# A change to a kernel

A Trainium2 kernel in raw Bass. Each change is traced through the code before it is run; then its result is given, and at the end why.

## The inputs

From the reference program:

~~~python
D_MODEL = 1024
BATCH = 1
SEQ = 512
DEPTH = 1
SB_HEADS = 16
SB_HEAD_DIM = 64
SB_WIDTH = SB_HEADS * SB_HEAD_DIM
RET_HEADS = 4
RET_QK_DIM = 256
RET_V_DIM = 2 * RET_QK_DIM
RET_QK_WIDTH = RET_HEADS * RET_QK_DIM
RET_V_WIDTH = RET_HEADS * RET_V_DIM
N_BRANCH = 2
BLOCK = 128
D_FF = -(-8 * D_MODEL // (3 * 256)) * 256
ROPE_BASE = 10000.0
EPS = 1e-6
N_MOD = 6
IN_SPLITS = (SB_WIDTH, 2 * SB_WIDTH, 3 * SB_WIDTH,
             3 * SB_WIDTH + RET_QK_WIDTH,
             3 * SB_WIDTH + 2 * RET_QK_WIDTH,
             3 * SB_WIDTH + 2 * RET_QK_WIDTH + RET_V_WIDTH,
             3 * SB_WIDTH + 2 * RET_QK_WIDTH + 2 * RET_V_WIDTH)
IN_WIDTH = 3 * SB_WIDTH + 2 * RET_QK_WIDTH + 2 * RET_V_WIDTH + N_BRANCH * D_MODEL
CHUNK = 64
D_MIX = D_MODEL
A_HEADS = 8
A_HEAD_DIM = 64
A_WIDTH = A_HEADS * A_HEAD_DIM
IDX_HEADS = 8
IDX_DIM = 32
TOPK_MAX = 256
B_HEADS = 4
B_KEY_DIM = 64
B_VAL_DIM = 128
B_WIDTH = B_HEADS * B_VAL_DIM
B_KEY_WIDTH = B_HEADS * B_KEY_DIM
def setup_inputs(seed=0):
    out = dict(first_inputs(seed))
    for name, value in second_inputs(seed + 1).items():
        if name != "x":
            out[name + "_2"] = value
    return out
def setup_inputs(seed=0):
    import zlib
    import numpy as np
    out = dict(_drawn_inputs(seed))
    spreads = {}
    factors = {'g_norm1': 2.819,
     'b_branch': 8.0,
     'g_norm2': 2.822,
     'b_gate_2': 8.0,
     'gla_norm_2': 6.794,
     'rel_bias_2': 3.732,
     'norm_ffn_2': 3.945,
     'norm_final_2': 2.834}
    for name, (base, spread) in spreads.items():
        noise = np.random.default_rng([zlib.crc32(name.encode()), seed]).standard_normal(out[name].shape)
        drawn = base * np.exp(spread * noise) if base else spread * noise
        out[name] = jnp.asarray(drawn.astype(out[name].dtype))
    for name, factor in factors.items():
        out[name] = (out[name] * factor).astype(out[name].dtype)
    return out
~~~

## The kernel

This version passes the check below. Parts that the changes do not touch are left out, as marked.

~~~python
import math
from contextlib import ExitStack
import numpy as np
import concourse.bass as bass
from concourse import mybir
F32 = mybir.dt.float32
F32R = mybir.dt.float32r
ALU = mybir.AluOpType
ACTF = mybir.ActivationFunctionType
AX = mybir.AxisListType
P = 128
S = 512
D = 1024
KT = D // P
# ... lines 15 to 22 left out
NROWS = 118
# ... lines 24 to 52 left out
class Queue:
    def __init__(self, name):
        self.name, self.ops, self.n, self.seen = name, [], 0, {}
    def put(self, fn, *after, count=True):
        need = {}
        for sem, value in flat(after):
            if self.seen.get(sem, 0) < value:
                need[sem] = max(need.get(sem, 0), value)
        self.seen.update(need)
        self.n += count
        self.ops.append((need, fn, self.name if count else None, 1))
        return (self.name, self.n) if count else None
    def last(self):
# ... lines 66 to 78 left out
        self.items, self.users, self.at, self.busy = items, [[] for _ in items], 0, [False] * len(items)
    def free(self):
        return not all(self.busy)
    def take(self):
        while all(self.busy):
            Ring.more()
        while self.busy[self.at % len(self.items)]:
            self.at += 1
        i = self.at % len(self.items)
        self.at += 1
        self.busy[i] = True
        return i, self.items[i], self.users[i]
    def give(self, i, *tokens):
        assert self.busy[i]
        self.busy[i] = False
        self.users[i] = list(tokens)
def program(nc, a, out, scratch):
    pe, dve, act, pool, sp = (Queue(n) for n in ("pe", "dve", "act", "pool", "sp"))
    dma_count = {}
    def dma(q, sem, fn, *after):
        need = {}
        for s_, v in flat(after):
            if q.seen.get(s_, 0) < v:
                need[s_] = max(need.get(s_, 0), v)
        q.seen.update(need)
        dma_count[sem] = dma_count.get(sem, 0) + 16
        q.ops.append((need, fn, sem, 16))
        return (sem, dma_count[sem])
    def fence():
        return [q.last() for q in (pe, dve, act, pool)]
    base = ExitStack()
    def sb(name, shape, dt=F32, ctx=base):
        return ctx.enter_context(nc.sbuf_tensor(name, shape, dt))
    V, A_, G, T_ = nc.vector, nc.scalar, nc.gpsimd, nc.tensor
    with base:
        bank = [base.enter_context(nc.psum_tensor(f"bank{i}", [P, S], F32)) for i in range(8)]
        GB, ZB, CB, OB = Ring(bank[0:3]), Ring(bank[3:5]), Ring(bank[5:7]), Ring(bank[7:8])
        STG = Ring([sb(f"stg{i}", [P, 2048]) for i in range(3)])
        WH = [sb(f"wh{i}", [P, 1024], F32R) for i in range(3)]
        WL = [sb(f"wl{i}", [P, 1024], F32R) for i in range(3)]
        WU = Ring(list(zip(WH, WL)))
        TMP = Ring([sb(f"tmp{i}", [P, S]) for i in range(8)])
        ident = sb("ident", [P, P])
        matf = sb("matf", [P, 4, P])
        matr = sb("matr", [P, 3, P], F32R)
        col = sb("col", [P, NROWS])
        mod = sb("mod", [P, 48])
        small = sb("small", [P, 320])
        XR = sb("XR", [P, KT, S])
        hH = sb("hH", [P, KT, S], F32R)
        hL = sb("hL", [P, KT, S], F32R)
        SQ = sb("SQ", [P, S])
        scol = [0]
        def cell(n):
# ... lines 133 to 143 stand in the diff
        z, zb, u = ZB.take()
        t = pe.put(lambda: T_.transpose(zb[:, 0:NROWS], rows[0:NROWS, 0:P], ident[0:NROWS, 0:NROWS]), t_rows, t_mats)
        t_col = dve.put(lambda: V.tensor_copy(col[:, :], zb[:, 0:NROWS]), t)
        ZB.give(z, t_col)
        TMP.give(i_rows, t)
        def C(name, k):
            j = ROWS[name][0] + k
            return col[:, j:j + 1]
        pair = sb("pair", [P, KT, 2])
        t_pair = dve.put(lambda: V.memset(pair[:, :, 0:1], 1.0))
        t_pair = [t_pair, dve.put(lambda: V.tensor_tensor(pair[:, :, 1], col[:, 88:96], col[:, 88:96], ALU.mult), t_col)]
        cact = cell(8)
        t_cact = act.put(lambda: A_.activation(cact, col[:, 0:8], ACTF.Silu), t_col)
        e6 = cell(1)
        t_eps = dve.put(lambda: V.memset(e6, EPS))
        blocks, jobs = [], []
        def wblock(src, kn, cols):
            blocks.append({"src": src, "kn": kn, "cols": cols, "loaded": False})
            return len(blocks) - 1
        def wcols(w, c0, cols=256, k0=0, kn=8):
            v = w[0] if len(w.shape) == 3 else w
            v = v.rearrange("(k p) c -> p k c", p=P)
            return wblock([(0, v[:, k0:k0 + kn, c0:c0 + cols])], kn, cols)
        def load(b):
            if b >= len(blocks) or blocks[b]["loaded"]:
                return
            blk = blocks[b]
            blk["loaded"] = True
            i, st, users = STG.take()
            view = st[:, 0:blk["kn"] * blk["cols"]].rearrange("p (k c) -> p k c", k=blk["kn"])
            toks = []
            for c0, src in blk["src"]:
                n = src.shape[2]
                toks.append(dma(sp, f"d_w{i}_{len(toks)}", lambda c0=c0, n=n, src=src: nc.sync.dma_start(view[:, :, c0:c0 + n], src), users))
            blk.update(slot=i, view=view, tok=toks, uses=[])
        def done_with(b, tok, last):
            blocks[b]["uses"].append(tok)
            if last:
                STG.give(blocks[b]["slot"], *blocks[b]["uses"])
        leng = [pool]
        def job(b, half, fn, by="c", last=None, raw=False):
            jobs.append({"b": b, "half": half, "fn": fn, "by": by, "raw": raw, "last": (half == 1) if last is None else last, "leng": leng[0]})
        def prep(j):
            b = j["b"]
            load(b)
            for n in (b + 1, b + 2):
                if n < len(blocks) and not blocks[n]["loaded"] and STG.free():
                    load(n)
            if j["raw"]:
                j["raw"](j)
                return
            blk = blocks[b]
            i, (wh, wl), users = WU.take()
            kn, cols = blk["kn"], blk["cols"]
            if j["by"] == "c":
                w = cols // 2 if cols > 128 else cols
                src = blk["view"][:, :, j["half"] * w:(j["half"] + 1) * w]
                kk, ww = kn, w
            else:
                kk, ww = min(2, kn - 2 * j["half"]), cols
                src = blk["view"][:, 2 * j["half"]:2 * j["half"] + kk, :]
            h = wh[:, 0:kk * ww].rearrange("p (k c) -> p k c", k=kk)
            lo = wl[:, 0:kk * ww].rearrange("p (k c) -> p k c", k=kk)
            th = act.put(lambda: A_.activation(h, src, ACTF.Copy), blk["tok"], users)
            if j["leng"] is pool:
                tl = pool.put(lambda: G.tensor_tensor(lo, src, h, ALU.subtract), th, users)
            else:
                tl = dve.put(lambda: V.tensor_tensor(lo, src, h, ALU.subtract), th, users)
            done_with(b, tl, j["last"])
            j.update(slot=i, h=h, l=lo, tok=[th, tl])
        def gemm(ps, w, xs, first, last, w0=0, x0=0, n=None, c0=0, after=()):
            tok = None
            for k in range(n):
                wh, wl = w["h"][:, w0 + k, c0:c0 + P], w["l"][:, w0 + k, c0:c0 + P]
                xh, xl = xs["h"](x0 + k), xs["l"](x0 + k)
                dep = [w["tok"], xs["tok"][x0 + k], after]
                pe.put(lambda wh=wh, xh=xh, k=k: T_.matmul(ps, wh, xh, start=(first and k == 0), stop=False), dep, count=False)
                pe.put(lambda wh=wh, xl=xl: T_.matmul(ps, wh, xl, start=False, stop=False), count=False)
                end = k == n - 1
                tok = pe.put(lambda wl=wl, xh=xh, st=(last and k == n - 1): T_.matmul(ps, wl, xh, start=False, stop=st), count=end)
                slot()
            return tok
        def acts(H, L, n):
            return {"h": lambda k: H[:, k, :], "l": lambda k: L[:, k, :], "H": H, "L": L, "tok": [None] * n}
        def split(src, x, k, tok, eh=act, el=dve, free=()):
            H, L = x["h"](k), x["l"](k)
            if eh is act:
                th = act.put(lambda: A_.activation(H, src, ACTF.Copy), tok, free)
            else:
                th = dve.put(lambda: V.tensor_copy(H, src), tok, free)
            if el is dve:
                tl = dve.put(lambda: V.tensor_tensor(L, src, H, ALU.subtract), tok, th, free)
            else:
                tl = pool.put(lambda: G.tensor_tensor(L, src, H, ALU.subtract), tok, th, free)
            x["tok"][k] = [th, tl]
            return tl
        fore = []
        def more():
            if later:
                flush()
# ... lines 244 to 255 left out
        rate = [0.0, 0.0]
        side = []
        def slot():
            if side and next(side[0], True):
                side.pop(0)
            rate[1] += rate[0]
            while rate[1] >= 1:
                rate[1] -= 1
                advance()
        later = []
        def due():
            for x in list(later):
                if x[0] <= 0:
                    later.remove(x)
                    x[1]()
                else:
                    x[0] -= 1
        def flush():
            while later:
                later.pop(0)[1]()
        def need(key):
            while key not in hold:
                more()
            return hold[key]
        def finish():
            flush()
            n = 0
# ... lines 283 to 289 stand in the diff
            return todo, steps
        plan = []
        def stage(steps=0):
            for j in jobs:
                plan.append(("job", j, steps))
            jobs.clear()
        def do(fn):
            plan.append(("do", fn, 0))
        h = acts(hH, hL, KT)
        hold = {}
        def ada_steps(j):
            blk = blocks[j["b"]]
# ... lines 302 to 314 stand in the diff
                for _ in j["steps"]:
                    pass
# ... lines 317 to 364 stand in the diff
        masks = sb("masks", [P, 3, S], ctx=phs)
        def load_masks():
            hold["mask"] = dma(pool, "d_mask", lambda: G.dma_start(masks[:, :, :], a["k_masks"][:, :, :]), fence())
        do(load_masks)
        osH = sb("osH", [P, KT, S], F32R, ctx=phs)
        osL = sb("osL", [P, KT, S], F32R, ctx=phs)
        QT = Ring([sb(f"q{i}", [P, S], ctx=phs) for i in range(3)])
        KTi = Ring([sb(f"k{i}", [P, S], ctx=phs) for i in range(3)])
        VT = Ring([sb(f"v{i}", [P, S], ctx=phs) for i in range(3)])
        ZS = Ring([sb(f"zs{i}", [P, S], ctx=phs) for i in range(5)])
        SPR = Ring([(sb(f"sph{i}", [P, S], F32R, ctx=phs), sb(f"spl{i}", [P, S], F32R, ctx=phs)) for i in range(5)])
        osb = acts(osH, osL, KT)
        phs_first = [None]
        def evac_fm(ring, scale, psg, tok, eng=None, alias=()):
            i, dst, users = ring.take()
            if eng is act:
                t = act.put(lambda: A_.activation(dst[:, :], psg[:, :], ACTF.Copy, scale=scale), tok, users, alias)
            else:
                t = dve.put(lambda: V.tensor_scalar(dst[:, :], psg[:, :], scale, None, ALU.mult), tok, users, alias)
            return i, dst, t
        def to_tokens(src, dst, tok, free, eng=dve, rows_=P):
            z, zb, users = ZB.take()
            for i in range(4):
                t = pe.put(lambda i=i: T_.transpose(zb[:, i * P:i * P + rows_], src[0:rows_, i * P:(i + 1) * P], ident[0:rows_, 0:rows_]),
                           tok, users, count=(i == 3))
            zv = zb[:, :].rearrange("p (i c) -> p i c", i=4)[:, :, 0:rows_]
            if eng is dve:
                t2 = dve.put(lambda: V.tensor_copy(dst, zv), t, free)
            else:
                t2 = act.put(lambda: A_.activation(dst, zv, ACTF.Copy), t, free)
            ZB.give(z, t2)
            return t, t2
        PATS = [(2, [(0, 2, 0), (1, 2, 256)]), (1, [(0, 1, 0), (0, 3, 384)]), (1, [(1, 1, 0), (1, 3, 384)]),
                (0, [(0, 0, 0)]), (0, [(1, 0, 0)])]
        def both_tables():
            act.put(lambda: A_.preload_act_table_set("natural_log_exp_and_others"), count=False)
        def attend_pair(p, q, k):
            if p == 0:
                both_tables()
            (qi, qt, tq), (ki, kt, tk) = q, k
            zs, sps = {}, {}
            where = {}
            def softplus(n):
                zi, zt, t2, jt, tt = zs[n]
# ... lines 409 to 415 stand in the diff
                z, zb, users = ZB.take()
                t = None
                for (hh, j, off) in secs:
                    w = S - P * j
                    where[hh, j] = (n, off)
                    t = pe.put(lambda hh=hh, j=j, off=off, w=w, zb=zb: T_.matmul(
                        zb[:, off:off + w], kt[64 * hh:64 * hh + 64, j * P:(j + 1) * P], qt[64 * hh:64 * hh + 64, j * P:S],
                        start=True, stop=True), tq, tk, users, t if m == 2 else None)
                zi, zt, us = ZS.take()
                t1 = dve.put(lambda zt=zt, zb=zb, m=m: V.scalar_tensor_tensor(zt[:, :], zb[:, :], 0.125, masks[:, m, :], ALU.mult, ALU.add), t, us, hold["mask"])
                ZB.give(z, t1)
                jt, tt, us = TMP.take()
                t2 = act.put(lambda tt=tt, zt=zt: A_.activation(tt[:, :], zt[:, :], ACTF.Abs), t1, us)
                t2 = act.put(lambda tt=tt: A_.activation(tt[:, :], tt[:, :], ACTF.Exp, scale=-1.0), t2)
                t2 = act.put(lambda tt=tt: A_.activation(tt[:, :], tt[:, :], ACTF.Ln, bias=1.0), t2)
                zs[n] = (zi, zt, t2, jt, tt)
                yield
                if n > 1:
                    softplus(n - 2)
                yield
            softplus(len(PATS) - 2)
            yield
            softplus(len(PATS) - 1)
            yield
            yield
            tqk = pe.last()
            pend = []
            for n, (m, secs) in enumerate(PATS):
                c, cb, users = CB.take()
                for (hh, j, off) in secs:
                    w = S - P * j
                    ops = []
                    for jj in range(j, 4):
                        nn, o2 = where[hh, jj]
                        w2 = S - P * jj
                        for half in (1, 2):
                            ops.append((TRI if jj == j else NEG1, sps[nn][half][:, o2:o2 + w2], off + w - w2, w2, sps[nn][3]))
                    for e, (mat, mov, o3, w2, td) in enumerate(ops):
                        t = pe.put(lambda mat=mat, mov=mov, o3=o3, w2=w2, e=e, ne=len(ops), cb=cb: T_.matmul(
                            cb[:, o3:o3 + w2], mat, mov, start=(e == 0), stop=(e == ne - 1)), td, t_mr, users, count=(e == len(ops) - 1))
                zi, zt = zs[n][:2]
                t1 = dve.put(lambda zt=zt, cb=cb: V.tensor_tensor(zt[:, :], cb[:, :], zt[:, :], ALU.add), t)
                CB.give(c, t1)
# ... lines 459 to 462 left out
            for n in sps:
                SPR.give(sps[n][0], pe.last())
# ... lines 465 to 469 left out
            for hh in range(2):
                for j in range(4):
                    n, off = where[hh, j]
                    w = S - P * j
                    t = pe.put(lambda hh=hh, j=j, n=n, off=off, w=w: T_.matmul(
# ... lines 475 to 485 left out
            tl = split(tt[:, :], osb, p, t1, eh=act, el=pool)
            TMP.give(jt, tl)
            yield
        pairs = {}
        def sb_job(kind, p):
            def fn(j):
                g, gb, users = GB.take()
                t = gemm(gb[:, :], j, h, True, True, n=KT, after=users)
                WU.give(j["slot"], t)
                if kind == "q":
                    pairs[p, "q"] = evac_fm(QT, 1.0, gb, t, act)
                    GB.give(g, pairs[p, "q"][2])
                elif kind == "k":
                    pairs[p, "k"] = evac_fm(KTi, 1.0, gb, t, act)
                    GB.give(g, pairs[p, "k"][2])
                else:
                    jt, tt, us = TMP.take()
                    t1 = act.put(lambda: A_.activation(tt[:, :], gb[:, :], ACTF.Copy), t, us)
                    GB.give(g, t1)
# ... lines 505 to 509 left out
                    later.append([1, turn])
                    fore.append(attend_pair(p, pairs[p, "q"], pairs[p, "k"]))
# ... lines 512 to 514 left out
        for p2 in range(4):
            bs = [wcols(w_in, base_ + p2 * 256) for base_ in ()]
            for kind, b0 in (("q", 0), ("k", 1024), ("v", 2048)):
                b = wcols(w_in, b0 + p2 * 256)
                job(b, 0, sb_job(kind, 2 * p2))
                job(b, 1, sb_job(kind, 2 * p2 + 1))
                if ada_left:
                    f0 = ada_left.pop(0)
                    job(wcols(a["w_ada"], f0 * P), 0, ada_job(f0), last=True, raw=ada_prep)
            stage(1)
        O_RQ, O_RK, O_RV, O_RG, O_BR = 3072, 4096, 5120, 7168, 9216
        def gate_sb(f):
            def fn(j):
                g, gb, users = GB.take()
                t = gemm(gb[:, :], j, h, True, True, n=KT, after=users)
                WU.give(j["slot"], t)
                t1 = act.put(lambda: A_.activation(XR[:, f, :], gb[:, :], ACTF.Sigmoid, bias=C("b_branch", f)), t)
                GB.give(g, t1)
# ... lines 533 to 537 left out
        for f2 in range(4):
            b = wcols(w_in, O_BR + f2 * 256)
            job(b, 0, gate_sb(2 * f2))
            job(b, 1, gate_sb(2 * f2 + 1))
            if ada_left:
                f0 = ada_left.pop(0)
                job(wcols(a["w_ada"], f0 * P), 0, ada_job(f0), last=True, raw=ada_prep)
        stage(1.0)
        do(finish)
        def proj_sb(f):
            def fn(j):
                g, gb, users = GB.take()
                t = gemm(gb[:, :], j, osb, True, True, n=KT, after=users)
                WU.give(j["slot"], t)
                t1 = dve.put(lambda: V.tensor_tensor(XR[:, f, :], gb[:, :], XR[:, f, :], ALU.mult), t, xr_tok[f])
                GB.give(g, t1)
                xr_tok[f] = t1
            return fn
        for f2 in range(4):
            b = wcols(a["w_proj_sb"], f2 * 256)
            job(b, 0, proj_sb(2 * f2))
            job(b, 1, proj_sb(2 * f2 + 1))
        stage()
# ... lines 561 to 563 left out
        do(new_phase)
# ... lines 565 to 568 left out
        def load_decay():
            hold["rot"] = dma(pool, "d_rot", lambda: G.dma_start(cosr[:, :, :], a["k_rot"][:, :, :]), alias[0])
            hold["dec"] = dma(pool, "d_dec", lambda: G.dma_start(decay[:, :, :], a["k_decay"][:, :, :]), alias[0])
        do(load_decay)
        RG = Ring([sb("rg0", [P, 4, S], ctx=phr)])
        ACC = sb("ACC", [P, KT, S], ctx=phr)
# ... lines 575 to 578 left out
        RQ = Ring([sb(f"rq{i}", [P, 2, S], ctx=phv) for i in range(2)])
        RK = Ring([sb(f"rk{i}", [P, 2, S], ctx=phv) for i in range(2)])
        RV = Ring([sb(f"rv{i}", [P, 4, S], ctx=phv) for i in range(2)])
# ... lines 582 to 584 left out
        def rot_job(what, hh, half, pair_={}):
            def fn(j):
                g, gb, users = GB.take()
                t = gemm(gb[:, :], j, h, True, True, n=KT, after=users)
# ... lines 589 to 592 left out
                g0, gb0, t0 = pair_["a"]
                i, dst, us = (RQ if what == "q" else RK).take()
                parts = []
                reads0, reads1 = [], []
                for o in range(2):
                    jt, ta, u1 = TMP.take()
                    r0 = dve.put(lambda ta=ta, o=o: V.tensor_tensor(ta[:, :], gb0[:, :], cosr[:, o, :], ALU.mult), t0, hold["rot"], u1)
                    jt2, tb, u2 = TMP.take()
                    r1 = dve.put(lambda tb=tb, o=o: V.tensor_tensor(tb[:, :], gb[:, :], cosr[:, 1 - o, :], ALU.mult), t, u2)
                    tt = pool.put(lambda ta=ta, tb=tb, o=o: G.tensor_tensor(dst[:, o, :], ta[:, :], tb[:, :], ALU.subtract if o == 0 else ALU.add), r0, r1, us, alias[0])
                    TMP.give(jt, tt)
                    TMP.give(jt2, tt)
                    parts.append(tt)
                GB.give(g0, r0)
                GB.give(g, r1)
                hd[hh, what] = (i, dst, parts)
            return fn
        def rv_job(hh, d):
            def fn(j):
                g, gb, users = GB.take()
                t = gemm(gb[:, :], j, h, True, True, n=KT, after=users)
                WU.give(j["slot"], t)
                jt, tt, us = TMP.take()
                t1 = act.put(lambda: A_.activation(tt[:, :], gb[:, :], ACTF.Copy), t, us)
                GB.give(g, t1)
                if d == 0:
                    i, dst, u2 = RV.take()
                    hd[hh, "v"] = (i, dst, [], list(flat([u2, alias[0]])))
                i, dst, toks, fr = hd[hh, "v"]
                def turn():
                    t2, t3 = to_tokens(tt, dst[:, :, d * P:(d + 1) * P], t1, fr, eng=act)
                    TMP.give(jt, t2)
                    toks.append(t3)
                later.append([1, turn])
                if hh == 3 and d == 3:
                    fore.append(retain(hh))
            return fn
        def rg_job(hh, d):
            def fn(j):
                g, gb, users = GB.take()
                t = gemm(gb[:, :], j, h, True, True, n=KT, after=users)
                WU.give(j["slot"], t)
                if d == 0:
                    i, dst, u2 = RG.take()
                    hd[hh, "g"] = (i, dst, [], list(flat([u2, alias[0]])))
                i, dst, toks, fr = hd[hh, "g"]
                t1 = act.put(lambda: A_.activation(dst[:, d, :], gb[:, :], ACTF.Silu), t, fr)
                GB.give(g, t1)
                toks.append(t1)
                if d == 3 and hh < 3:
                    fore.append(retain(hh))
            return fn
        RPAT = [[(0, 0)], [(1, 0), (3, 384)], [(2, 0)]]
        def rsqrt_rows(sq, tok, n, pause=0):
            o, ob, users = OB.take()
            for i in range(4):
                t = pe.put(lambda i=i: T_.matmul(ob[:, i:i + 1], sq[:, i * P:(i + 1) * P], ONEC, start=True, stop=True), tok, users, t_mats, count=(i == 3))
# ... lines 650 to 657 left out
        def spread_steps(o, ob, sums, tok, n, extra=None, pause=0):
            act.put(lambda: A_.preload_act_table(ACTF.Sqrt), count=False)
            ci, (v, w), cu = rcell.take()
            if extra is None:
                t1 = act.put(lambda: A_.activation(v, sums, ACTF.Sqrt, bias=e6, scale=1.0 / n), tok, t_eps, cu)
            else:
                t1 = dve.put(lambda: V.scalar_tensor_tensor(w, sums, 1.0 / n, extra[0], ALU.mult, ALU.add), tok, extra[1], cu)
# ... lines 665 to 667 left out
            for i in range(4):
                t3 = dve.put(lambda i=i: V.tensor_scalar(tt[:, i * P:(i + 1) * P], ident[:, :], w[:, i:i + 1], None, ALU.mult), t2, us, t_mats)
            for _ in range(pause):
                yield
            for i in range(4):
                t4 = pe.put(lambda i=i: T_.matmul(ob[:, i * P:(i + 1) * P], ONES, tt[:, i * P:(i + 1) * P], start=True, stop=True), t3, t1, count=(i == 3))
            TMP.give(jt, t4)
            rcell.give(ci, t3)
            return o, ob, t4
# ... lines 677 to 679 left out
        def retain(hh):
# ... lines 681 to 685 left out
            for n, secs in enumerate(RPAT):
                z, zb, users = ZB.take()
                for (j, off) in secs:
                    w = S - P * j
                    for kk in range(2):
                        t = pe.put(lambda j=j, off=off, w=w, kk=kk, zb=zb: T_.matmul(
                            zb[:, off:off + w], k[:, kk, j * P:(j + 1) * P], q[:, kk, j * P:S], start=(kk == 0), stop=(kk == 1)),
                            tq, tk, users, count=(kk == 1))
                jt, tt, us = TMP.take()
                for (j, off) in secs:
                    w = S - P * j
                    t1 = dve.put(lambda tt=tt, zb=zb, off=off, w=w: V.tensor_tensor(tt[:, off:off + w], zb[:, off:off + w], decay[:, hh, 0:w], ALU.mult), t, us, hold["dec"])
                    sc[j] = (tt, off, t1)
                ZB.give(z, t1)
                held.append(jt)
# ... lines 701 to 705 left out
            for d in range(4):
                c, cb, users = CB.take()
                for j in range(4):
                    tt, off, ts = sc[j]
                    w = S - P * j
                    t = pe.put(lambda tt=tt, off=off, j=j, w=w, d=d, cb=cb: T_.matmul(
                        cb[:, j * P:S], v[:, j, d * P:(d + 1) * P], tt[:, off:off + w], start=(j == 0), stop=(j == 3)),
                        ts, tv, users, count=(j == 3))
                jt, tt, us = TMP.take()
                t1 = act.put(lambda tt=tt, cb=cb: A_.activation(tt[:, :], cb[:, :], ACTF.Square), t, us)
                t2 = dve.put(lambda d=d, cb=cb: V.tensor_tensor(g[:, d, :], cb[:, :], g[:, d, :], ALU.mult), t, tg, t1)
                CB.give(c, t1, t2)
                if d == 0:
                    t3 = dve.put(lambda tt=tt: V.tensor_copy(SQ[:, :], tt[:, :]), t1, SQU[0])
                else:
                    t3 = pool.put(lambda tt=tt: G.tensor_tensor(SQ[:, :], SQ[:, :], tt[:, :], ALU.add), t1, t3)
# ... lines 722 to 733 left out
            for d in range(4):
                t4 = dve.put(lambda d=d: V.tensor_tensor(g[:, d, :], g[:, d, :], rsb[:, :], ALU.mult), t)
                tl = split(g[:, d, :], orx, d, t4, eh=act, el=dve, free=[or_free[0], alias[0]])
                yield
            OB.give(o, t4)
            RG.give(gi, tl, orx["tok"])
            hold["or", hh] = True
        def pret_job(hh, f):
            def fn(j):
                if f == 0:
                    need(("or", hh))
                for e in range(2):
                    ff = f + e
                    g, gb, users = GB.take()
                    t = gemm(gb[:, :], j, orx, True, True, n=4, c0=e * P, after=users)
                    if hh == 0:
                        t1 = act.put(lambda ff=ff, gb=gb: A_.activation(ACC[:, ff, :], gb[:, :], ACTF.Copy), t, alias[0])
                    else:
                        t1 = dve.put(lambda ff=ff, gb=gb: V.tensor_tensor(ACC[:, ff, :], gb[:, :], ACC[:, ff, :], ALU.add), t, acc_tok[ff])
                    GB.give(g, t1)
# ... lines 754 to 759 left out
        def pret_jobs(hh):
            for c in range(2):
                b = wcols(a["w_proj_ret"], c * 512, cols=512, k0=4 * hh, kn=4)
                job(b, 0, pret_job(hh, 4 * c))
                job(b, 1, pret_job(hh, 4 * c + 2))
        def qk_jobs(hh):
            for what, o0 in (("q", O_RQ), ("k", O_RK)):
                b = wcols(w_in, o0 + hh * 256)
                job(b, 0, rot_job(what, hh, 0))
                job(b, 1, rot_job(what, hh, 1))
        def v_jobs(hh):
            for dd in range(2):
                b = wcols(w_in, O_RV + hh * 512 + dd * 256)
                job(b, 0, rv_job(hh, 2 * dd))
                job(b, 1, rv_job(hh, 2 * dd + 1))
        def g_jobs(hh):
            for dd in range(2):
                b = wcols(w_in, O_RG + hh * 512 + dd * 256)
                job(b, 0, rg_job(hh, 2 * dd))
                job(b, 1, rg_job(hh, 2 * dd + 1))
        for hh in range(3):
            qk_jobs(hh)
            v_jobs(hh)
            stage(0.55)
# ... lines 784 to 786 left out
            stage(0)
        qk_jobs(3)
        stage(0.9)
        g_jobs(3)
        v_jobs(3)
        stage(0.2)
        pret_jobs(2)
        stage(0.9)
        pret_jobs(3)
        stage(0)
        do(finish)
        phv.close()
        mH = sb("mH", [P, KT, S], F32R, ctx=phr)
        mL = sb("mL", [P, KT, S], F32R, ctx=phr)
        X2 = sb("X2", [P, 4, D], ctx=phr)
        mg = acts(mH, mL, KT)
        do(new_phase)
        do(lambda: hold.update(x=dma(act, "d_x2", lambda: A_.dma_start(X2[:, :, :], a["x"][0].rearrange("(i p) d -> p i d", p=P)), alias[0])))
        def gate_ret(f):
            def fn(j):
                g, gb, users = GB.take()
                t = gemm(gb[:, :], j, h, True, True, n=KT, after=users)
                WU.give(j["slot"], t)
                jt, tt, us = TMP.take()
                t1 = act.put(lambda: A_.activation(tt[:, :], gb[:, :], ACTF.Sigmoid, bias=C("b_branch", 8 + f)), t, us)
                GB.give(g, t1)
                t2 = dve.put(lambda: V.tensor_tensor(ACC[:, f, :], ACC[:, f, :], tt[:, :], ALU.mult), t1, acc_tok[f])
                TMP.give(jt, t2)
                t3 = dve.put(lambda: V.tensor_tensor(XR[:, f, :], ACC[:, f, :], XR[:, f, :], ALU.add), t2, xr_tok[f])
                split(XR[:, f, :], mg, f, t3, eh=act, el=dve, free=alias[0])
            return fn
        for f2 in range(4):
            b = wcols(w_in, O_BR + 1024 + f2 * 256)
            job(b, 0, gate_ret(2 * f2))
            job(b, 1, gate_ret(2 * f2 + 1))
        stage(0)
        def add_square(f, tok):
            jt, tt, us = TMP.take()
            t1 = act.put(lambda: A_.activation(tt[:, :], XR[:, f, :], ACTF.Square), tok, us)
            def sums():
                if f == 0:
                    hold["sum"] = OB.take()
                o, ob, users = hold["sum"]
                for i in range(4):
                    t = pe.put(lambda i=i: T_.matmul(ob[:, 2 * i:2 * i + 2], tt[:, i * P:(i + 1) * P], pair[:, f, :], start=(f == 0 and i == 0),
                                                     stop=(f == KT - 1 and i == 3), skip_group_check=True), t1, users, t_pair, count=(i == 3))
                TMP.give(jt, t)
                if f == KT - 1:
                    hold["sums"] = (o, ob, t)
            later.append([1, sums])
        def sums_by_token():
            flush()
            o, ob, t = hold["sums"]
            return o, ob, ob[:, 0:8].rearrange("p (i c) -> p i c", c=2), t
        def out_job(f):
            def fn(j):
                z, zb, users = ZB.take()
                for i in range(4):
                    tz = pe.put(lambda i=i: T_.transpose(zb[:, i * P:(i + 1) * P], X2[:, i, f * P:(f + 1) * P], ident[:, :]),
                                hold["x"], users, count=(i == 3))
                jt, tt, us = TMP.take()
                t2 = act.put(lambda: A_.activation(tt[:, :], zb[:, :], ACTF.Copy), tz, us)
                ZB.give(z, t2)
                g, gb, users = GB.take()
                t = gemm(gb[:, :], j, mg, True, True, n=KT, after=users)
                WU.give(j["slot"], t)
                t1 = dve.put(lambda: V.scalar_tensor_tensor(XR[:, f, :], gb[:, :], mod[:, 16 + f:17 + f], tt[:, :], ALU.mult, ALU.add), t, t2, mod_tok, mg["tok"][f])
                GB.give(g, t1)
# ... lines 855 to 858 left out
        for f2 in range(4):
            b = wcols(a["w_out"], f2 * 256)
            job(b, 0, out_job(2 * f2))
            job(b, 1, out_job(2 * f2 + 1))
        stage(0)
# ... lines 864 to 866 left out
        def norm_to_h(mult, shift, rst, key_tok):
            free = ("pe", pe.n)
            for k in range(KT):
                jt, tt, us = TMP.take()
                t = dve.put(lambda k=k, tt=tt: V.scalar_tensor_tensor(tt[:, :], XR[:, k, :], mult(k), rst, ALU.mult, ALU.mult), key_tok, xr_tok[k], us)
                last = t
                if shift is None:
                    tl = split(tt[:, :], h, k, t, eh=act, el=pool if k % 2 else dve, free=free)
                else:
                    H, L = h["h"](k), h["l"](k)
                    th = act.put(lambda k=k, tt=tt, H=H: A_.activation(H, tt[:, :], ACTF.Identity, bias=shift(k)), t, free)
                    tl = dve.put(lambda k=k, tt=tt, H=H, L=L: V.scalar_tensor_tensor(L, tt[:, :], shift(k), H, ALU.add, ALU.subtract), th, free)
                    h["tok"][k] = [th, tl]
                TMP.give(jt, tl)
            return last
        def norm2():
            o, ob, sm, t = sums_by_token()
            o, rsb, t = spread(o, ob, sm[:, :, 0], t, D)
            t_a = dve.put(lambda: V.scalar_tensor_tensor(A2, mod[:, 32:40], 1.0, col[:, 80:88], ALU.add, ALU.mult), mod_tok)
            OB.give(o, norm_to_h(lambda k: A2[:, k:k + 1], lambda k: mod[:, 24 + k:25 + k], rsb[:, :], [t, t_a]))
        do(norm2)
        def ffn(tag, wa, a0, wu, u0, wd, epilogue, tokens=False, x_in=h, n_free=0, factor=None):
# ... lines 889 to 891 left out
            f_x = {"h": lambda k: hH[:, k, :] if k < n_free else fH[:, k - n_free, :],
# ... lines 893 to 896 left out
            do(start)
            def au_job(which, t_, keep={}):
                def fn(j):
                    g, gb, users = GB.take()
                    t = gemm(gb[:, :], j, x_in, True, True, n=KT, after=users)
                    WU.give(j["slot"], t)
                    tf = need(factor) if factor else None
                    if which == "a":
                        jt, tt, us = TMP.take()
                        if factor:
                            t1 = dve.put(lambda: V.tensor_tensor(tt[:, :], gb[:, :], RT[:, :], ALU.mult), t, tf, us)
                            GB.give(g, t1)
                            t1 = act.put(lambda: A_.activation(tt[:, :], tt[:, :], ACTF.Silu), t1)
                            t1 = pool.put(lambda: G.tensor_tensor(tt[:, :], tt[:, :], RT[:, :], ALU.mult), t1)
                        else:
                            t1 = act.put(lambda: A_.activation(tt[:, :], gb[:, :], ACTF.Silu), t, us)
                            GB.give(g, t1)
# ... lines 914 to 917 left out
                    GB.give(g, t2)
                    tl = split(tt[:, :], f_x, t_, t2, eh=act, el=dve, free=st["free"])
                    TMP.give(jt, tl)
                return fn
            for lot, (f0, n) in enumerate(((0, FA), (FA, FT - FA))):
                for f2 in range(n // 2):
                    for which, w, c0 in (("a", wa, a0), ("u", wu, u0)):
                        b = wcols(w, c0 + (f0 + 2 * f2) * P)
                        job(b, 0, au_job(which, 2 * f2))
                        job(b, 1, au_job(which, 2 * f2 + 1))
                stage(1.5)
                do(finish)
                if not tokens:
                    bk = {}
                    def down_job(f, x0, n_, first, last, lot=lot):
                        def fn(j):
                            if first:
                                bk[f] = GB.take()
                            g, gb, users = bk[f]
                            t = gemm(gb[:, :], j, f_x, first, last, x0=x0, n=n_, after=users)
                            WU.give(j["slot"], t)
                            if last:
                                GB.give(g, epilogue(f, gb, t, lot))
                            if f == KT - 1 and last:
                                st["free"] = [t]
                        return fn
                    for f2 in range(4):
                        x0 = 0
                        for n_ in (((6, 6)) if n == 12 else (5, 5)):
                            b = wcols(wd, f2 * 256, k0=f0 + x0, kn=n_)
                            job(b, 0, down_job(2 * f2, x0, n_, x0 == 0, x0 + n_ == n))
                            job(b, 1, down_job(2 * f2 + 1, x0, n_, x0 == 0, x0 + n_ == n))
                            x0 += n_
                    stage(0)
                else:
                    bk = {}
                    def tok_job(ch, x0, n_, first, last, lot=lot, n=n):
                        def fn(j):
                            if first:
                                for i in range(4):
                                    ring = (GB, GB, GB, OB, ZB, ZB, CB, CB)[4 * (ch % 2) + i]
                                    bk[i] = (ring, *ring.take())
                            steps = [(kk, i) for kk in range(n_) for i in range(4)]
                            if last:
                                steps = [(kk, i) for i in range(4) for kk in range(n_)]
                            for kk, i in steps:
                                wh, wl = j["h"][:, kk, :], j["l"][:, kk, :]
                                if True:
                                    ring, g, gb, users = bk[i]
                                    xh, xl = (f_x[n_](x0 + kk)[:, i * P:(i + 1) * P] for n_ in "hl")
                                    s0, s1 = first and kk == 0, last and kk == n_ - 1
                                    pe.put(lambda gb=gb, xh=xh, wh=wh, s0=s0: T_.matmul(gb[:, :], xh, wh, start=s0, stop=False),
# ... lines 970 to 978 left out
                    for ch in range(2):
                        x0 = 0
# ... lines 981 to 991 left out
        def split_scaled(f, tok, g_, x, free):
            H, L = x["h"](f), x["l"](f)
            th = act.put(lambda: A_.activation(H, XR[:, f, :], ACTF.Copy, scale=g_), tok, free)
            tl = dve.put(lambda: V.scalar_tensor_tensor(L, XR[:, f, :], g_, H, ALU.mult, ALU.subtract), th, free)
            x["tok"][f] = [th, tl]
        RT = SQ
# ... lines 998 to 1008 left out
        def factors3():
# ... lines 1010 to 1013 left out
            t4 = dve.put(lambda: V.tensor_scalar(m1s, sm[:, :, 0], 1.0, None, ALU.mult), t)
            o, r2, t2 = yield from spread_steps(o, ob, sm[:, :, 1], t, D, extra=(m1c, t1), pause=7)
            t5 = dve.put(lambda: V.tensor_copy(RT[:, :], r2[:, :]), t2)
# ... lines 1017 to 1043 left out
        BIA = Ring([sb(f"bia{i}", [P, S], ctx=ph2) for i in range(2)])
# ... lines 1045 to 1075 left out
        def fm_job(dst, scale=1.0, key=None):
# ... lines 1077 to 1121 left out
        def select():
            for i in (1, 2, 3):
# ... lines 1124 to 1126 left out
                for hh in range(9):
                    last = got
# ... lines 1129 to 1164 left out
        def gla():
# ... lines 1166 to 1169 left out
            for r in range(2):
# ... lines 1171 to 1182 left out
                t3 = dve.put(lambda y=y, e=e: V.scalar_tensor_tensor(y[:, :], y[:, :], 0.0, e[:, :], ALU.max, ALU.add), t2)
                t4 = dve.put(lambda y=y, e=e: V.tensor_tensor_scan(e[:, :], reset[:, :], y[:, :], 0.0, ALU.mult, ALU.add), t3, tk2["reset"])
                yield
                ev = e[:, :].rearrange("p (c t) -> p c t", t=64)
                last = ev[:, :, 63:64]
                t5 = act.put(lambda r=r, last=last: A_.activation(decs[:, 8 * r:8 * r + 8], last, ACTF.Exp, scale=-1.0 / 16), t4)
# ... lines 1189 to 1210 left out
            for r in range(2):
# ... lines 1212 to 1241 left out
                for hh in range(2):
# ... lines 1243 to 1270 left out
                    t4 = act.put(lambda oo=oo, qq=qq: A_.activation(qq[:, :], oo[:, :], ACTF.Square), t3, uq)
# ... lines 1272 to 1330 left out
        def attn():
            items = [(hh, i) for hh in range(8) for i in range(4)]
            st, outb, biases = {}, {}, {}
            def load_bias(hh):
                jb, bias, ub = BIA.take()
                ap = bass.AP(scratch.tensor, hh * P * 640 + 127, [[639, P], [1, 512]])
                biases[hh] = (jb, bias, dma(sp, f"d_b{jb}", lambda: nc.sync.dma_start(bias[:, :], ap), ub, tk2["F"]))
            def logits(n):
# ... lines 1339 to 1342 left out
                jb, bias, tb = biases[hh]
# ... lines 1344 to 1358 left out
            def exps(n):
                jl, lg, w, t3 = st[n]
                t4 = act.put(lambda: A_.activation(lg[:, 0:w], lg[:, 0:w], ACTF.Exp, bias=nmx[:, n:n + 1], accum_out=rsm[:, n:n + 1]), t3)
                st[n] = [jl, lg, w, t4]
            def shares(n):
                jl, lg, w, t4 = st[n]
                r_ = rsm[:, n:n + 1]
                t5 = dve.put(lambda: V.reciprocal(r_, r_), t4)
# ... lines 1367 to 1448 left out
        XT = sb("XT", [P, 4, D], ctx=phl)
        GFB = sb("GFB", [P, D], ctx=phl)
# ... lines 1451 to 1470 left out
        def fin_epi(ch, i, gb, t, lot):
            dst = XT[:, i, ch * S:(ch + 1) * S]
# ... lines 1473 to 1492 left out
        def end(i, t2):
            t3 = dve.put(lambda: V.tensor_tensor(fd[:, i:i + 1], fs[:, i:i + 1], fs[:, 4 + i:5 + i], ALU.add), t2, hold["s", 0, i])
# ... lines 1495 to 1497 left out
            t4 = act.put(lambda: A_.activation(lo, lo, ACTF.Copy, scale=fr[:, i:i + 1]), t3, hold["x", 0, i])
            t5 = dve.put(lambda: V.scalar_tensor_tensor(hi, hi, fr[:, i:i + 1], GFB[:, S:2 * S], ALU.mult, ALU.mult), t3, hold["gfb"])
# ... lines 1500 to 1562 left out
~~~

## The check

Each version is built for the chip and then run in the instruction-level simulator with its race detector on. The run must end, and the outputs must be finite and agree with the reference within bounds. A version can fail by a data race, a semaphore race, a deadlock, NaN or inf, wrong values, a read of memory that it has not written, or a refusal by the build. The simulator fills memory that was never written with NaN and refuses most reads of bytes that still belong to an earlier tile.

## Change 1, to the kernel above

~~~diff
--- before.py
+++ after.py
@@ -133,11 +133,10 @@
             scol[0] += n
             assert scol[0] <= 320
             return small[:, scol[0] - n:scol[0]]
+        i_rows, rows, u = TMP.take()
+        t_rows = dma(act, "d_r", lambda: A_.dma_start(rows[0:NROWS, 0:P], a["rows"]))
         t_mats = [dma(act, "d_m0", lambda: A_.dma_start(ident[:, :], a["k_mats"][:, 0, :])),
                   dma(act, "d_m1", lambda: A_.dma_start(matf[:, :, :], a["k_mats"][:, 1:5, :]))]
-        i_rows, rows, u = TMP.take()
-        t_rows = []
-        t_rows.append(dma(act, "d_r", lambda: A_.dma_start(rows[0:NROWS, 0:P], a["rows"])))
         t_mr = dve.put(lambda: V.tensor_copy(matr[:, :, :], matf[:, 0:3, :]), t_mats)
         TRI, NEG1, ONE1 = (matr[:, n, :] for n in range(3))
         ONES, ONEC = matf[:, 2, :], matf[:, 2, 0:1]
@@ -283,7 +282,6 @@
             while fore:
                 advance()
                 n += 1
-            print("LEFT", n)
         def run(steps=0, drain=False):
             todo = list(jobs)
             jobs.clear()
@@ -302,13 +300,13 @@
             jt, tt, us = TMP.take()
             acc = tt[:, 0:256]
             t = dve.put(lambda: V.tensor_scalar(acc, blk["view"][:, 0, :], cact[:, 0:1], None, ALU.mult), blk["tok"], t_cact, us)
-            for k in range(1, KT):
+            for k in range(1, 5):
                 yield
                 t = dve.put(lambda k=k: V.scalar_tensor_tensor(acc, blk["view"][:, k, :], cact[:, k:k + 1], acc, ALU.mult, ALU.add), t)
-            done_with(j["b"], t, True)
             j["acc"] = (jt, tt, t)
         def ada_prep(j):
             j["steps"] = ada_steps(j)
+            j["now"] = not first_done
             side.append(j["steps"])
         def ada_job(f0):
             def fn(j):
@@ -317,48 +315,68 @@
                 jt, tt, t = j["acc"]
                 def sums(t0=t):
                     z, zb, users = ZB.take()
+                    blk = blocks[j["b"]]
                     for f in range(2):
-                        tok = pe.put(lambda f=f: T_.matmul(zb[:, f:f + 1], tt[:, f * P:(f + 1) * P], ONEC, start=True, stop=True), t0, users)
+                        for k in range(5, KT):
+                            pe.put(lambda f=f, k=k: T_.matmul(zb[:, f:f + 1], blk["view"][:, k, f * P:(f + 1) * P], cact[:, k:k + 1], start=(k == 5), stop=False),
+                                   blk["tok"], t_cact, users, count=False)
+                        tok = pe.put(lambda f=f: T_.matmul(zb[:, f:f + 1], tt[:, f * P:(f + 1) * P], ONEC, start=False, stop=True), t0, t_mats)
                     TMP.give(jt, tok)
+                    done_with(j["b"], tok, True)
                     r = ROWS["b_ada"][0] + f0
                     t = dve.put(lambda: V.tensor_tensor(mod[:, f0:f0 + 2], zb[:, 0:2], col[:, r:r + 2], ALU.add), tok, t_col)
                     mod_tok.append(t)
                     ZB.give(z, t)
-                later.append([1, sums])
+                if j["now"]:
+                    sums()
+                else:
+                    later.append([0, sums])
             return fn
         mod_tok = []
-        for f0 in range(0, 16, 2):
-            job(wcols(a["w_ada"], f0 * P), 0, ada_job(f0), last=True, raw=ada_prep)
-        stage()
         ph1 = ExitStack()
         phx = ExitStack()
         X = sb("X", [P, 4, D], ctx=phx)
-        t_x = dma(pool, "d_x", lambda: G.dma_start(X[:, :, :], a["x"][0].rearrange("(i p) d -> p i d", p=P)))
         ss, sd, rs = cell(4), cell(4), cell(4)
         A1 = cell(8)
-        def norm_first():
-            flush()
+        first_done = []
+        def load_x():
+            hold["x0"] = [dma(act, f"d_xx{i}", lambda i=i: A_.dma_start(X[:, i, :], a["x"][0, i * P:(i + 1) * P, :])) for i in range(4)]
+        def rows_first():
             for i in range(4):
                 for q in range(2):
-                    jt, tt, us = TMP.take()
                     dst = ss[:, i:i + 1] if q == 0 else sd[:, i:i + 1]
-                    t = act.put(lambda tt=tt, i=i, q=q, dst=dst: A_.activation(tt[:, :], X[:, i, q * S:(q + 1) * S], ACTF.Square, accum_out=dst), t_x, us)
-                    TMP.give(jt, t)
+                    t = act.put(lambda i=i, q=q, dst=dst: A_.activation(hH[:, i * 2 + q, :], X[:, i, q * S:(q + 1) * S], ACTF.Square, accum_out=dst), hold["x0"][i])
             t = dve.put(lambda: V.tensor_tensor(ss, ss, sd, ALU.add), t)
             t = act.put(lambda: A_.activation(sd, ss, ACTF.Sqrt, bias=e6, scale=1.0 / D), t, t_eps)
             t_rs = dve.put(lambda: V.reciprocal(rs, sd), t)
             tx = [dve.put(lambda i=i: V.tensor_scalar(X[:, i, :], X[:, i, :], rs[:, i:i + 1], None, ALU.mult), t_rs) for i in range(4)]
+            for k in range(KT):
+                g, gb, users = GB.take()
+                for i in range(4):
+                    t = pe.put(lambda i=i, k=k, gb=gb: T_.transpose(gb[:, i * P:(i + 1) * P], X[:, i, k * P:(k + 1) * P], ident[:, :]),
+                               tx[i], t_mats, users, count=(i == 3))
+                xn_tok.append(act.put(lambda k=k, gb=gb: A_.activation(XR[:, k, :], gb[:, :], ACTF.Copy), t))
+                GB.give(g, xn_tok[k])
+        xn_tok = []
+        def norm_first():
+            flush()
+            first_done.append(True)
             t_a = dve.put(lambda: V.scalar_tensor_tensor(A1, mod[:, 8:16], 1.0, col[:, 56:64], ALU.add, ALU.mult), mod_tok)
             for k in range(KT):
-                z, zb, users = (ZB, CB)[k % 2].take()
-                for i in range(4):
-                    t = pe.put(lambda i=i, k=k, zb=zb: T_.transpose(zb[:, i * P:(i + 1) * P], X[:, i, k * P:(k + 1) * P], ident[:, :]),
-                               tx[i], t_mats, users, count=(i == 3))
                 jt, tt, us = TMP.take()
-                t2 = act.put(lambda k=k, zb=zb, tt=tt: A_.activation(tt[:, :], zb[:, :], ACTF.Identity, bias=mod[:, k:k + 1], scale=A1[:, k:k + 1]), t, t_a, mod_tok, us)
-                (ZB, CB)[k % 2].give(z, t2)
-                tl = split(tt[:, :], h, k, t2, eh=dve, el=dve)
+                H, L = h["h"](k), h["l"](k)
+                th = act.put(lambda k=k, H=H: A_.activation(H, XR[:, k, :], ACTF.Identity, bias=mod[:, k:k + 1], scale=A1[:, k:k + 1]), xn_tok[k], t_a, mod_tok)
+                t2 = dve.put(lambda k=k, tt=tt: V.tensor_scalar(tt[:, :], XR[:, k, :], A1[:, k:k + 1], mod[:, k:k + 1], ALU.mult, ALU.add), xn_tok[k], us)
+                tl = dve.put(lambda tt=tt, H=H, L=L: V.tensor_tensor(L, tt[:, :], H, ALU.subtract), t2, th)
+                h["tok"][k] = [th, tl]
                 TMP.give(jt, tl)
+        do(load_x)
+        for f0 in range(0, 16, 2):
+            job(wcols(a["w_ada"], f0 * P), 0, ada_job(f0), last=True, raw=ada_prep)
+            if f0 == 6:
+                stage()
+                do(rows_first)
+        stage()
         do(norm_first)
         phx.close()
         phs = ExitStack()
@@ -409,7 +427,7 @@
                 si, (sh, sl), us = SPR.take()
                 t3 = dve.put(lambda: V.scalar_tensor_tensor(tt[:, :], zt[:, :], 0.0, tt[:, :], ALU.max, ALU.add), t2)
                 t4 = dve.put(lambda: V.tensor_copy(sh[:, :], tt[:, :]), t3, us)
-                t5 = dve.put(lambda: V.tensor_tensor(sl[:, :], tt[:, :], sh[:, :], ALU.subtract), t4, us)
+                t5 = pool.put(lambda: G.tensor_tensor(sl[:, :], tt[:, :], sh[:, :], ALU.subtract), t4, us)
                 TMP.give(jt, t5)
                 sps[n] = (si, sh, sl, t5)
             for n, (m, secs) in enumerate(PATS):
~~~

### Trace

1. Inventory in diff order.
   - Hunk 1: the `rows` TMP take and its DMA on `d_r` move ahead of `d_m0` and `d_m1`. `t_rows` becomes one token instead of a list.
   - Hunk 2: the `print` in `finish` goes.
   - Hunk 3: `ada_steps` accumulates k = 0..4 on DVE instead of 0..7. `done_with` leaves it, and `ada_prep` records `now`.
   - Hunk 4, `sums`: PE takes k = 5..7 straight from the staged weights into a ZB bank, then adds the ones-matmul. The STG slot is released there.
   - Hunk 4, first norm: it splits into `load_x` (act DMAs `d_xx0..3`), `rows_first` (Square scratch in `hH`, transposes through GB, results in `XR`) and a new `norm_first`. The plan order changes.
   - Hunk 5: `sl` in `softplus` is written by pool instead of DVE.

2. Hunk 1. The token is a plain `(sem, value)` pair, which `put` already receives elsewhere in its `after` arguments. The transpose of `rows` still names `t_rows, t_mats`. `rows` is the first TMP slot in both versions. Closed by that transpose's dependencies.

3. Does the ada arithmetic still cover every row block? DVE starts with k = 0, and `range(1, 5)` adds 1, 2, 3, 4. PE adds `range(5, KT)` = 5, 6, 7, so all eight are present once. In each matmul the stationary operand is `blk["view"][:, k, f*P:(f+1)*P]`, [128,128], and the moving operand is `cact[:, k:k+1]`, [128,1], giving the weighted partition sum. The last one, with `ONEC`, sums `tt` over partitions. All are F32 operands in SBUF and the output is PSUM.

4. Could the second group's start spoil the first? For f=0 the order is start at k=5, add 6, add 7, then add ones with stop. Only then does f=1 start. The Trainium skill's PSUM page says the start flag clears written bits over the bank, not data. Column 0 is finished by then, so its value survives, and DVE reads both columns after `tok`.

5. Is the stage slot given back too early? `done_with(j["b"], tok, True)` passes the f=1 ones-matmul token. That matmul comes after all six staged reads on PE, and the tensor-engine page states that matmuls complete in program order. It follows `t0`, the end of the DVE chain whose steps each wait on the previous `t`. The next DMA therefore follows all readers.

6. Can three STG slots jam? In the first phase `now` is true because `first_done` is empty, so `sums()` runs inside the job function and releases at once; the old code also released there when no gemm slot had advanced the side steps. Later jobs queue `[0, sums]`, and a full ring calls `Ring.more()`. The printed start of `more` flushes `later` when it is nonempty. The runner's look-ahead is not printed; no jam follows from the printed lines.

7. `rows_first`. Each Square waits on `hold["x0"][i]`, and `do(load_x)` precedes it in the plan. Scratch goes to `hH[:, 0..7, :]`, one slot per (i, q), with sums into `ss` and `sd`. DVE adds them after the last act token; the in-place scaling waits on `t_rs`; the transposes wait on `tx[i]`, `t_mats` and the GB users. Each evacuation into `XR[:, k, :]` waits on the counted fourth transpose. Every link has a token.

8. Could the scratch collide with the true `hH`? In `norm_first`, `th` writes `hH[:, k, :]` after waiting on `xn_tok[k]`, an act token later than all eight Squares. That wait orders the overwrite. `gate_sb` later overwrites `XR`, after a gemm that waited for every `[th, tl]`, and `tl` follows `t2`, so the XR reads are done.

9. X's memory is reused after `phx.close()`. The masks DMA waits on `fence()`, and the attention tensors are filled behind gemms that depend on `h`, hence on every transpose of X.

10. `norm_first`, first trip. DVE gets `t_a = dve.put(... A1 ...), mod_tok)`. Next on DVE for k=0 comes `t2 = dve.put(lambda k=k, tt=tt: V.tensor_scalar(tt[:, :], XR[:, k, :], A1[:, k:k + 1], mod[:, k:k + 1], ALU.mult, ALU.add), xn_tok[k], us)`. It reads `A1[:, 0:1]`, which the instruction just ahead of it writes. Does any dependency of `t2` imply `t_a`?
   - `xn_tok[0]` is an act token from `rows_first`, issued before `t_a` exists.
   - `us`: slot 0 held `rows`; the eight ada jobs take slots 1..7 and 0, assuming no unseen take. The k=0 take lands on slot 1, whose user is the PE `tok` of an ada job, also older than `t_a`.
   - `mod` is safe: `t_a` itself waited on `mod_tok` on the same queue.

   So nothing makes `t2` wait for `t_a`.

11. Does DVE queue order close it? The vector-engine page says the drain does not make a same-engine read after write safe, and names a [P,1] per-partition scalar operand from the previous op as read stale. That is this shape exactly. The old code had only act read `A1`, with `t_a` named; here only `th` names it, and that wait is on act. `norm_to_h` passes `[t, t_a]` as its key to the DVE reader.

12. Middle and last trips. `tl` for k=0 waits on `t2`, a later value of the DVE count than `t_a`, so from then on DVE has waited past `t_a`. For k=3 and k=7 the reads of `A1` are ordered. The gap is the k=0 trip alone. Whether the unprinted emission code adds own-engine waits cannot be seen; `put` itself filters only by `seen`, and nothing has recorded that value.

13. Hunk 5. Pool's `sl` write waits on `t4`, which follows `t3` on DVE, so `tt` and `sh` are ready. All its operands are in SBUF, so the GPSIMD bar on PSUM is not met. The PE readers wait on `t5`, which follows `t4`; TMP is returned with `t5`.

14. Weighing. One fault stands: the write of `A1` by `t_a` and its read by the first `t2` on DVE have no wait between them. It exists on every schedule, since DVE issues them back to back. Stale bytes there would be never-written NaN, but the unordered pair itself is what the race detector should report first. The forecast is a data race on `A1`, with some doubt over unseen emission code.

Verdict before the run: it fails with a data race (chance of passing: 20 in 100).

### Result

The version failed with a data race.

~~~text
RaceCondition: Single-core race (core 0)
READ(small) without proper synchronization with prior op WRITE(small) which is DVE instruction #61, but this READ is only synchronized with DVE instructions through #60.
Prior Instruction I-3328 : DVE TensorScalarPtr wait:S[s_dve]>=60 out=[dt.float32@small_set+21:[[320, 128], [1, 8]]] in=[dt.float32@mod_set+8:[[48, 128], [1, 8]], 1, dt.float32@col_set+56:[[118, 128], [1, 8]]] op0=AluOpType.add reverse0=False op1=AluOpType.mult reverse1=False apply_transpose=False is_tensor_scalar_addr=False is_scalar_tensor_tensor=True is_tensor_tensor_scan=False negate_second_output=False  update:S[s_dve]++1
Current Instruction I-3330 : DVE TensorScalarPtr wait:S[s_act]>=11 out=[dt.float32@tmp1_set:[[512, 128], [1, 512]]] in=[dt.float32@XR_set:[[4096, 128], [1, 512]], dt.float32@small_set+21:[[320, 128], [1, 1]], dt.float32@mod_set:[[48, 128], [1, 1]]] op0=AluOpType.mult reverse0=False op1=AluOpType.add reverse1=False apply_transpose=False is_tensor_scalar_addr=False is_scalar_tensor_tensor=False is_tensor_tensor_scan=False negate_second_output=False  update:S[s_dve]++1
~~~

## Trying a fix

Step 10 found it: DVE #61 (I-3328) is `t_a`, writing eight `A1` values at `small_set+21`; I-3330 is the k=0 `t2` into `tmp1_set`, waiting only on `s_act` 11, with DVE known through #60. `t2` must name `t_a`.

~~~diff
--- before.py
+++ after.py
@@ -367,5 +367,5 @@
                 H, L = h["h"](k), h["l"](k)
                 th = act.put(lambda k=k, H=H: A_.activation(H, XR[:, k, :], ACTF.Identity, bias=mod[:, k:k + 1], scale=A1[:, k:k + 1]), xn_tok[k], t_a, mod_tok)
-                t2 = dve.put(lambda k=k, tt=tt: V.tensor_scalar(tt[:, :], XR[:, k, :], A1[:, k:k + 1], mod[:, k:k + 1], ALU.mult, ALU.add), xn_tok[k], us)
+                t2 = dve.put(lambda k=k, tt=tt: V.tensor_scalar(tt[:, :], XR[:, k, :], A1[:, k:k + 1], mod[:, k:k + 1], ALU.mult, ALU.add), xn_tok[k], t_a, us)
                 tl = dve.put(lambda tt=tt, H=H, L=L: V.tensor_tensor(L, tt[:, :], H, ALU.subtract), t2, th)
                 h["tok"][k] = [th, tl]
~~~

`put` turns `t_a` into a wait for `s_dve` 61 on the k=0 `t2`; later trips find it in `seen`. The instruction counts and the space stay the same, and `t_a` is issued earlier on the same queue, so no deadlock can come of it. The remaining risk is a fault the race hid: the mixed DVE and PE sums, the early stage order, or the pool write of `sl`. The trace found those ordered, so a pass is likely. Chance of passing: 88 in 100.

The patched version passed the check.

The patched version passed, so the added `t_a` supplied the missing wait; it was not run on a chip. The patch cures the fault with one needed wait on the first trip and gives up no part of the change. The print removal, the mixed DVE and PE sums and the pool write of `sl` were not tested alone. No other printed line reads `A1` without naming `t_a`.

## Why change 1 failed

The deciding rule, from the message and the Trainium skill's VectorE page, is that DVE program order does not order a read after a write. Before the change the only reader of `A1` was on act and named `t_a`. A chip could read the scalar stale: that page measured stale [P,1] scalars on trn2 between consecutive DVE ops with no semaphore. This kernel on a chip is not run.

The trace in hindsight. The forecast was right. Step 10 decided it by asking which dependency of `t2` implies `t_a` and finding none; step 11 closed off queue order as an excuse. Step 12 holds too: `tl` waits on `t2`, so later trips are ordered.

The doubt in steps 10, 12 and 14 about unseen takes and emission code is settled by the message, for this pair. Step 6 rested partly on the unprinted look-ahead of the runner; the patched version keeps that code and did not hang in its run.

To carry over. When an operation moves from ScalarE to VectorE and reads what an earlier VectorE instruction computes, such as a [P,1] scalar, check that one of its own waits, or a wait or an explicit drain already made on its queue after the producer, implies that the producer has completed. A wait that only the sibling ScalarE instruction makes does not cover it.
